# A change to a kernel

A Trainium2 kernel in Tile. Each change is traced through the code before it is run; then its result is given, and at the end why.

## The inputs

From the reference program:

~~~python
D_MODEL = 1024
BATCH = 1
SEQ = 256
DEPTH = 1
D_MIX = D_MODEL
D_MLSTM = D_MIX // 2
D_MOBA = D_MIX - D_MLSTM
MLSTM_HEADS = 4
MLSTM_HEAD_DIM = D_MLSTM // MLSTM_HEADS
MLSTM_CHUNK = 64
CONV_WIDTH = 4
MOBA_HEADS = 8
MOBA_HEAD_DIM = D_MOBA // MOBA_HEADS
MOBA_BLOCK = 256
MOBA_TOPK = 3
MOBA_Q_CHUNK = 32
N_GROUPS = 4
EXPERTS_PER_GROUP = 8
N_EXPERTS = N_GROUPS * EXPERTS_PER_GROUP
EXPERT_TOPK = 2
D_EXPERT = 512
MOE_ROW_BLOCK = 256
EPS = 1e-6
IN_COLS = 4 * D_MLSTM + 2 * MLSTM_HEADS + 3 * D_MOBA
kernel_name = 'hymba_mlstm_moba_hmoe_adaln'
_drawn_inputs = setup_inputs
def setup_inputs(seed: int = 0) -> dict:
    key = jax.random.key(seed)
    ks = jax.random.split(key, 24)
    f32 = jnp.float32
    def nrm(k, shape, sc):
        return sc * jax.random.normal(k, shape, f32)
    L = DEPTH
    x = nrm(ks[0], (BATCH, SEQ, D_MODEL), 1.0)
    c = nrm(ks[1], (BATCH, D_MODEL), 1.0)
    w_ada = nrm(ks[2], (L, D_MODEL, 6 * D_MODEL), 0.5 * D_MODEL ** -0.5)
    b_ada = nrm(ks[3], (L, 6 * D_MODEL), 0.02)
    g_norm1 = 1.0 + nrm(ks[4], (L, D_MODEL), 0.02)
    w_in = nrm(ks[5], (L, D_MODEL, IN_COLS), D_MODEL ** -0.5)
    w_conv = nrm(ks[6], (L, CONV_WIDTH, 2 * D_MLSTM), CONV_WIDTH ** -0.5)
    b_conv = nrm(ks[7], (L, 2 * D_MLSTM), 0.02)
    b_i = nrm(ks[8], (L, MLSTM_HEADS), 0.1)
    b_f = jnp.linspace(3.0, 6.0, MLSTM_HEADS, dtype=f32) + nrm(ks[9], (L, MLSTM_HEADS), 0.1)
    b_gates = jnp.concatenate([b_i, b_f], axis=-1)
    g_mlstm_head = 1.0 + nrm(ks[10], (L, D_MLSTM), 0.02)
    w_out = nrm(ks[11], (L, D_MIX, D_MODEL), D_MIX ** -0.5)
    g_norm2 = 1.0 + nrm(ks[12], (L, D_MODEL), 0.02)
    w_router_group = nrm(ks[13], (L, D_MODEL, N_GROUPS), D_MODEL ** -0.5)
    b_router_group = nrm(ks[14], (L, N_GROUPS), 0.01)
    w_router_expert = nrm(ks[15], (L, D_MODEL, N_EXPERTS), D_MODEL ** -0.5)
    b_router_expert = nrm(ks[16], (L, N_EXPERTS), 0.01)
    w_expert_gate = nrm(ks[17], (L, N_EXPERTS, D_MODEL, D_EXPERT), D_MODEL ** -0.5)
    w_expert_up = nrm(ks[18], (L, N_EXPERTS, D_MODEL, D_EXPERT), D_MODEL ** -0.5)
    w_expert_down = nrm(ks[19], (L, N_EXPERTS, D_EXPERT, D_MODEL), D_EXPERT ** -0.5)
    g_final = 1.0 + nrm(ks[20], (D_MODEL,), 0.02)
    return {'x': x, 'c': c, 'w_ada': w_ada, 'b_ada': b_ada, 'g_norm1': g_norm1, 'w_in': w_in,
            'w_conv': w_conv, 'b_conv': b_conv, 'b_gates': b_gates, 'g_mlstm_head': g_mlstm_head,
            'w_out': w_out, 'g_norm2': g_norm2, 'w_router_group': w_router_group,
            'b_router_group': b_router_group, 'w_router_expert': w_router_expert,
            'b_router_expert': b_router_expert, 'w_expert_gate': w_expert_gate,
            'w_expert_up': w_expert_up, 'w_expert_down': w_expert_down, 'g_final': g_final}
def setup_inputs(seed=0):
    import zlib
    import numpy as np
    out = dict(_drawn_inputs(seed))
    spreads = {}
    factors = {'b_ada': 2.911,
     'g_norm1': 8.0,
     'b_conv': 8.0,
     'g_mlstm_head': 8.0,
     'g_norm2': 6.048,
     'b_router_group': 8.0,
     'b_router_expert': 7.072,
     'g_final': 2.95}
    for name, (base, spread) in spreads.items():
        noise = np.random.default_rng([zlib.crc32(name.encode()), seed]).standard_normal(out[name].shape)
        drawn = base * np.exp(spread * noise) if base else spread * noise
        out[name] = __import__('jax').numpy.asarray(drawn.astype(out[name].dtype))
    for name, factor in factors.items():
        out[name] = (out[name] * factor).astype(out[name].dtype)
    return out
~~~

## The kernel

This version passes the check below. Parts that the changes do not touch are left out, as marked.

~~~python
import math
from contextlib import ExitStack
import concourse.bass as bass
import concourse.tile as tile
from concourse import mybir
from concourse.bass import ds
from concourse.masks import make_identity
from concourse._compat import with_exitstack
F32 = mybir.dt.float32
F32R = mybir.dt.float32r
BF16 = mybir.dt.bfloat16
I32 = mybir.dt.int32
# ... lines 13 to 16 left out
P = 128
D = 1024
S = 256
NT = 2
KC = 8
MH = 4
AH = 8
NE = 32
NG = 4
EPG = 8
DE = 512
SL = 32
EPS = 1e-6
BIG = 4096.0
NEG = -1.0e30
MAXB = S * 2 // SL
RING = 19
SLOT = 4 * 520
LOADS = """
    ga0 B1 B2 ga1 B3 A00 A01 ka0 A02 A03 ka1 va0 va1 qm0 A20 qm1 A21 A22 A23 km0 km1 vm0 vm1 A40 om0 A41 om1 A42 A43 W2 W3
    A30 A31 W0 A32 W1 A33 A50 A51 A52 A53
""".split()
PLAN = """
    scl:24 hs0:-2 hs1:-2 sb1:1 hs2:1 hs3:1 sb2:3 hs4:3 hs5:3 sb3:4 hs6:4 hs7:4 a00:4 a01:4 a02:6 a03:6 a04:9 a05:9
    a24:20 a25:21 a26:22 a27:23 a44:39 a45:40 a46:41 a47:42 a34:53 a35:54 a36:55 a37:56 a54:62 a55:63 a56:64 a57:64
    ldga0:-3 ldga1:-3 ldA00:-3 ldA01:-3 ldA02:-3 ldA03:-3 ldka0:-3 ldka1:-3 ldva0:-3 ldva1:-3 ldqm0:-3 ldqm1:2
    ldkm0:10 ldkm1:14 ldvm0:15 ldvm1:15 ldA20:-3 ldom0:19 ldom1:19 ldA21:4 ldA22:5 ldA23:5 ldA40:17 ldW2:22 ldW3:33
    ldA41:19 ldA42:20 ldW0:41 ldW1:42 ldA43:21 ldA30:37 ldA31:40 ldA32:41 ldA33:45 ldA50:49 ldA51:51 ldA52:53 ldA53:53
    gw0:5 gw1:6 ad0:13 shc:13 sbq:14 sbk:18 hf0:13 hf1:13 hf2:13 hf3:13 hf4:14 hf5:14 hf6:16 hf7:16 eq0:8 eq1:8 eq2:8
    eq3:8 bq0:17 bq1:17 bq2:17 bq3:17 ek0:18 ek1:18 ek2:18 ek3:18 eva0:24 eva1:24 vm1:33 gp0:18 gp1:20 glog:20 gcum:23
    grow:26 gcol:33 gs0:26 gs1:26 gs2:26 gs3:27 gs4:27 gs5:27 gs6:28 gs7:28 dec0:30 dec1:30 dec2:31 dec3:31 am0:20
    ae0:20 ap0:23 av0:25 ae1:20 ap1:24 av1:26 am2:22 ae2:22 ap2:25 av2:26 ae3:22 ap3:26 av3:28 an3:28 am4:23 ae4:23
    ap4:26 av4:29 ae5:23 ap5:28 av5:30 am6:27 ae6:27 ap6:30 av6:31 ae7:27 ap7:31 av7:32 an7:32 c0_3:32 c0_2:33 c0_1:33
    c0_0:33 c1_3:32 c1_2:33 c1_1:33 c1_0:33 c2_3:32 c2_2:33 c2_1:33 c2_0:33 c3_3:32 c3_2:33 c3_1:33 c3_0:33 c4_3:40
    c4_2:41 c4_1:41 c4_0:41 c5_3:40 c5_2:41 c5_1:41 c5_0:41 c6_3:40 c6_2:41 c6_1:41 c6_0:41 c7_3:40 c7_2:41 c7_1:41
    c7_0:41 silu:44 evm0:48 evm1:48 mn:56 mg0:57 mg1:57 hta:32 ms0:51 ms1:51 ms2:52 ms3:52 mp0:54 mp1:55 ht4:36 ht5:36
    ht6:38 ht7:38 ht0:61 ht1:62 ht2:63 ht3:64 row2:16 row5:60 ad2:26 pb1:53 ad4:50 sc2:50 ad3:58 sc3:58 ad5:64 tri:40
    a20:18 a21:19 a22:20 a23:21 a40:38 a41:39 a42:40 a43:41 a30:51 a31:52 a32:53 a33:54 a50:58 a51:59 a52:60 a53:61
    xta:55 xu0:71 xu1:70 xT0:71 xT1:71 lb:73 xq0:71 xq1:70 sqt:70 ldB1:-3 ldB2:-3 ldB3:-3 pb2:72 pd1:30 pd2:70
"""
PLAN = {k: int(v) for k, v in (w.split(":") for w in PLAN.split())}
ON_POOL_L = {s for s in range(72) if (s % 2 if 28 <= s < 64 else s % 3 == 2 and s < 66)}
ON_DVE_H = set()
ON_DVE_A = {0: range(6), 2: range(8), 4: range(6), 3: range(6), 5: range(6)}
@with_exitstack
def tile_hymba_layer(
    ctx: ExitStack,
    tc: tile.TileContext,
    x: bass.AP,
    c: bass.AP,
    w_ada: bass.AP,
    b_ada: bass.AP,
    g_norm1: bass.AP,
    w_in: bass.AP,
# ... lines 71 to 83 left out
    g_final: bass.AP,
    out: bass.AP,
    dbg=None,
):
    nc = tc.nc
    V, A, G, T = nc.vector, nc.scalar, nc.gpsimd, nc.tensor
    cp = ctx.enter_context(tc.tile_pool(name="cp", bufs=1))
    wk = ctx.enter_context(tc.tile_pool(name="wk", bufs=2))
    ring = ctx.enter_context(tc.tile_pool(name="ring", bufs=RING))
    def const(shape, name, dt=F32):
        return cp.tile(shape, dt, name=name, tag=name)
    def slot(name):
        return ring.tile([P, SLOT], F32, name=name, tag="w")
    def slot_r(name, b, n):
        return ring.tile([P, SLOT], F32R, name=name, tag="w")[:, :b * n].rearrange("p (b n) -> p b n", b=b)
    def slot3(name, b, n=None):
        n = n or 2048 // b
        return slot(name)[:, :b * n].rearrange("p (b n) -> p b n", b=b)
    ident = const([P, P], "ident")
    make_identity(nc, ident)
    ones = const([P, P], "ones")
    V.memset(ones, 1.0)
# ... lines 106 to 113 left out
    G.dma_start(pk[0:32, :], w_conv.rearrange("o j (r q) -> (o j r) q", q=P))
    G.dma_start(pk[32:40, :], rows(b_conv))
    G.dma_start(pk[40:44, :], rows(g_mlstm_head))
    G.dma_start(pk[44:52, :], rows(g_norm2))
# ... lines 118 to 123 left out
    G.dma_start(gbias, b_gates[0].partition_broadcast(P))
    G.dma_start(rbias[:, 0:NG], b_rg[0].partition_broadcast(P))
    G.dma_start(rbias[:, NG:36], b_re[0].partition_broadcast(P))
    G.dma_start(colp[:, 0, :], b_ada[0, 3 * D:4 * D].rearrange("(p j) -> p j", j=KC))
    G.dma_start(colp[:, 1, :], b_ada[0, 4 * D:5 * D].rearrange("(p j) -> p j", j=KC))
    G.dma_start(colp[:, 2, :], g_norm2[0].rearrange("(p j) -> p j", j=KC))
    G.dma_start(wrg, w_rg[0].rearrange("(p j) n -> p j n", j=KC))
    G.dma_start(wre, w_re[0].rearrange("(p j) n -> p j n", j=KC))
    tri_i = const([P, P], "tri_i")
    G.affine_select(out=tri_i, in_=ones, pattern=[[1, P]], compare_op=ALU.is_ge, fill=0.0,
# ... lines 134 to 136 left out
    G.affine_select(out=cmask, in_=cmask, pattern=[[-1, S]], compare_op=ALU.is_ge, fill=NEG,
# ... lines 138 to 140 left out
    wg = const([P, KC, 32], "wg")
    G.memset(wg, 0.0)
# ... lines 143 to 146 left out
    iot = const([P, SL], "iot")
    G.iota(iot, pattern=[[1, SL]], base=0, channel_multiplier=0, allow_small_or_imprecise_dtypes=True)
    rev = const([P, SL], "rev")
    V.tensor_scalar(rev, iot, -1.0, float(SL), op0=ALU.mult, op1=ALU.add)
    gate1 = cp.tile([P, D], F32, name="gate1", tag="gate1")
    gate2 = const([P, D], "gate2")
    hsel = gate1[0:MH, 0:MH * P].rearrange("p (h n) -> p h n", h=MH)
    V.memset(hsel, -1.0)
    G.affine_select(out=hsel, in_=hsel, pattern=[[1, MH], [0, P]], compare_op=ALU.is_equal, fill=0.0, base=0, channel_multiplier=-1)
# ... lines 156 to 166 left out
        A.activation(r, ss, AF.Sqrt, scale=1.0 / n, bias=eps)
        V.reciprocal(r, r)
        return r
    def rms_rstd(src, tb, junk, name):
        ss = wk.tile([P, 1], F32, name=name + "s", tag="ss")
        A.activation(junk, src[:, tb, :], AF.Square, accum_out=ss)
        return rstd_of(ss, D, name)
    def load_ada(sec, q):
        w = slot(f"wa{sec}_{q}")[:, :2 * D].rearrange("p (k n) -> p k n", k=2)
        nc.sync.dma_start(w, w_ada[0, q * 2 * P:(q + 1) * 2 * P, sec * D:(sec + 1) * D]
                          .rearrange("(k p) n -> p k n", p=P))
        AW[sec, q] = w
    AW, ACC, AP, ROWS = {}, {}, {}, {}
    csb = const([P, KC, 32], "csb")
    def ada_part(sec, t, g):
        if sec in (0, 1):
            return t.rearrange("p (j g m) -> p g j m", j=KC, g=4)[:, g]
        return t[:, g * S:(g + 1) * S]
    def ada_dve(sec, kc):
        w = AW[sec, kc // 2][:, kc % 2, :]
        if sec not in ACC:
            acc = ACC[sec] = wk.tile([P, D], F32, name=f"acc{sec}", tag="acc")
            V.tensor_scalar(acc, w, csil[:, kc:kc + 1], None, op0=ALU.mult)
        else:
            V.scalar_tensor_tensor(ACC[sec], w, csil[:, kc:kc + 1], ACC[sec], op0=ALU.mult, op1=ALU.add)
    def ada_mm(sec, kcs, first=True, last=True):
        if first:
            AP[sec] = bank(f"pa{sec}", (P, S))
        srcs = [(csb[:, kc, :], AW[sec, kc // 2][:, kc % 2, :]) for kc in kcs]
        if last and sec in ACC:
            srcs.append((ones[:, 0:32], ACC[sec]))
        for i, (a, b) in enumerate(srcs):
            for g in range(4):
                o = AP[sec][32 * g:32 * g + 32, :]
                if sec in (0, 1):
                    o = o.rearrange("p (j m) -> p j m", j=KC)
                T.matmul(o, a, ada_part(sec, b, g), start=first and i == 0, stop=last and i == len(srcs) - 1)
    def own_column(p, n, inner, dst, name):
        t = wk.tile([P, 32 * n], F32, name=name, tag="sm", bufs=3)
        if inner:
            V.tensor_tensor(t.rearrange("p (j m) -> p j m", j=n), p.rearrange("p (j m) -> p j m", j=n),
                            m32.unsqueeze(1).to_broadcast([P, n, 32]), op=ALU.mult)
            V.tensor_reduce(dst, t.rearrange("p (j m) -> p j m", j=n), axis=AX.X, op=ALU.add)
        else:
            V.tensor_tensor(t.rearrange("p (m j) -> p m j", j=n), p.rearrange("p (m j) -> p m j", j=n),
                            m32.unsqueeze(2).to_broadcast([P, 32, n]), op=ALU.mult)
            V.tensor_reduce(dst, t.rearrange("p (m j) -> p j m", j=n), axis=AX.X, op=ALU.add)
    BG = {}
    def ada_row(sec):
        bg = BG[sec] = wk.tile([P, S], F32, name=f"bg{sec}", tag="bg", bufs=1)
        G.memset(bg, 0.0)
        G.dma_start(bg.rearrange("(g i) n -> g i n", g=4)[:, 0, :],
                    b_ada[0, sec * D:(sec + 1) * D].rearrange("(g n) -> g n", g=4))
    def ada_rows(sec):
        r = ROWS[sec] = wk.tile([P, S], F32, name=f"rows{sec}", tag="rows", bufs=1)
        V.tensor_tensor(r, AP[sec], BG[sec], op=ALU.add)
    dram = ctx.enter_context(tc.tile_pool(name="dram", bufs=2, space=bass.MemoryType.DRAM))
    def ada_out(sec):
        BG[sec] = dram.tile([4, S], F32, name=f"gd{sec}", tag="gd")
        G.dma_start(BG[sec], ROWS[sec].rearrange("(g i) n -> g i n", g=4)[:, 0, :])
    def ada_bcast(sec, dst):
        G.dma_start(dst, BG[sec].rearrange("g n -> (g n)").partition_broadcast(P))
    SB = {}
    def load_scale1(b):
        SB[b] = slot3(f"wb{b}", KC)
        nc.sync.dma_start(SB[b], w_ada[0, :, D + b * S:D + (b + 1) * S].rearrange("(k p) n -> p k n", p=P))
# ... lines 233 to 244 left out
    for tb in range(NT):
# ... lines 246 to 249 left out
    with tc.manual_schedule(engines={mybir.EngineType.DVE, mybir.EngineType.Activation}):
# ... lines 251 to 254 left out
        for tb in range(NT):
            r = rstd_of(ssq[:, tb:tb + 1], D, f"r1_{tb}")
            V.tensor_scalar(xn[:, tb, :], x1[:, tb, :], r, None, op0=ALU.mult)
        A.activation(csil, ckt, AF.Silu)
        V.tensor_copy(csb, csil.unsqueeze(2).to_broadcast([P, KC, 32]))
# ... lines 260 to 274 left out
            kc = 2 * k2 + k
            for tb in range(NT):
                T.transpose(p[:, k, tb * P:(tb + 1) * P], xn[:, tb, kc * P:(kc + 1) * P], ident)
        A.activation(xnT[:, 2 * k2:2 * k2 + 2, :], p, AF.Copy)
    pkt = bank("pkt", (P, 56))
    T.transpose(pkt, pa_, ident[:56, :56])
    A.activation(col[:, 0:56], pkt, AF.Copy)
    scale1(0)
    LA, NB = 3, 4
    hH = slot_r("hH", KC, S)
    hL = slot_r("hL", KC, S)
    WI, PJ, WS = {}, {}, {}
    CH = {"ga": (2048, 520, True), "ka": (2568, 512, True), "va": (3080, 512, False), "qm": (0, 512, True),
          "km": (512, 512, True), "vm": (1024, 512, False), "om": (1536, 512, False)}
    ORDER = list(CH)
    steps = [(c, kc) for c in ORDER for kc in range(KC)]
    steps += [((h, half), kc) for half in (1, 0) for h in range(2) for kc in range(4 * half, 4 * half + 4)]
    NSTEP = len(steps)
    def load_in(c, h):
        c0, n, _ = CH[c]
        w = slot(f"wi_{c}{h}")[:, :4 * n].rearrange("p (k n) -> p k n", k=4)
        nc.sync.dma_start(w, w_in[0, h * 512:(h + 1) * 512, c0:c0 + n].rearrange("(k p) n -> p k n", p=P))
        WI[c, h] = w
    def w_of(c, kc):
        if isinstance(c, tuple):
            return WO[kc // 2][:, kc % 2, c[0] * 512:(c[0] + 1) * 512]
        n = CH[c][1]
        return WI[c, kc // 4][:, kc % 4, n - 512:n]
# ... lines 303 to 306 left out
    def split(s):
        c, kc = steps[s]
        src = w_of(c, kc)
        hi = wk.tile([P, 512], F32R, name=f"wh{s}", tag="wh", bufs=NB)
        lo = wk.tile([P, 512], F32R, name=f"wl{s}", tag="wl", bufs=NB)
        if s in ON_DVE_H:
            V.tensor_copy(hi, src)
        else:
            A.activation(hi, src, AF.Copy)
        (G if s in ON_POOL_L else V).tensor_tensor(lo, src, hi.bitcast(F32), op=ALU.subtract)
        WS[s] = hi, lo
    def mm3(p, aH, aL, bH, bL, first, last):
        T.matmul(p, aH, bH, start=first, stop=False)
        T.matmul(p, aH, bL, start=False, stop=False)
        T.matmul(p, aL, bH, start=False, stop=last)
    def step(s):
# ... lines 323 to 339 left out
        if CH[c][2]:
# ... lines 341 to 361 left out
    def shift_cols():
        own_column(AP[0], KC, True, sh1, "d0")
        V.tensor_tensor(sh1, sh1, bsh1, op=ALU.add)
        V.tensor_copy(shb, sh1.unsqueeze(2).to_broadcast([P, KC, 32]))
# ... lines 366 to 385 left out
    vv = lazy(lambda: slot("vv"))
    hh = lazy(lambda: slot3("hh", NT))
    cvb = lazy(lambda: slot3("cvb", 8))
    def va(tb):
        return vv()[:, tb * 512:(tb + 1) * 512]
    def vm():
        return vv()[:, 1024:1024 + NT * MH * 129].rearrange("p (t h n) -> p t h n", t=NT, h=MH)
    def evac_q(fb):
        A.activation(qka()[:, fb, :], PJ["ga"][fb // 2][:, fb % 2, :], AF.Copy)
    def evac_k(fb):
        A.activation(qka()[:, 4 + fb, :], PJ["ka"][fb // 2][:, fb % 2, :], AF.Identity, bias=pbias[:, 1, fb:fb + 1])
    def bias_q(fb):
        V.tensor_scalar(qka()[:, fb, :], qka()[:, fb, :], pbias[:, 0, fb:fb + 1], None, op0=ALU.add)
    def evac_va(tb):
        A.activation(va(tb), PJ["va"][tb], AF.Copy)
    def evac_vm(tb):
        A.activation(vm()[:, tb, :, 0:128], PJ["vm"][tb].rearrange("p (h d) -> p h d", h=MH), AF.Copy)
    rsum = const([P, NT, AH], "rsum")
    rr = const([P, NT, AH], "rr")
    SC, PT, PV, SM = {}, {}, {}, {}
# ... lines 406 to 408 left out
        for tb in range(NT):
# ... lines 410 to 417 left out
        for tb in range(NT):
# ... lines 419 to 423 left out
        for tb in range(NT):
# ... lines 425 to 434 left out
    def attn_pv(h):
# ... lines 436 to 439 left out
        T.matmul(pv[:, h % 4, 0, :], PT[h][:, 0, :], va(0)[:, vs], start=True, stop=True)
        T.matmul(pv[:, h % 4, 1, :], PT[h][:, 1, :], va(0)[:, vs], start=True, stop=False)
        T.matmul(pv[:, h % 4, 1, :], PT[h][:, 2, :], va(1)[:, vs], start=False, stop=True)
    def attn_norm(h):
        pv = PV[0]
        if h % 4 == 3:
            V.reciprocal(rr[:, :, h - 3:h + 1], rsum[:, :, h - 3:h + 1])
            for tb in range(NT):
                c0 = 512 + 64 * (h - 3)
                V.tensor_tensor(hh()[:, tb, c0:c0 + 256].rearrange("p (h d) -> p h d", d=64), pv[:, :, tb, :],
                                rr[:, tb, h - 3:h + 1].unsqueeze(2).to_broadcast([P, 4, 64]), op=ALU.mult)
    gt = const([P, NT, 8], "gt")
    lf = const([P, NT, MH], "lf")
    la = const([P, NT, MH], "la")
    fcum = const([P, NT, MH], "fcum")
    am = const([P, NT, MH], "am")
    emt = const([P, NT, MH], "emt")
    mx = [g[0:MH, 512:512 + P + S] for g in (gate1, gate2)]
    for m in mx:
        G.memset(m[:, 0:P], 0.0)
    def gate_w(h):
        G.tensor_copy(wg[:, 4 * h:4 * h + 4, 0:8], WI["ga", h][:, :, 0:8])
    GS = {}
    def gate_rows8():
        p = bank("pgr", (P, S))
        for kc in range(KC):
            g = kc % 4
            T.matmul(p[32 * g:32 * g + 32, :], wg[:, kc, :], xnT[:, kc, :], start=kc < 4, stop=kc >= 4)
        GS[0] = wk.tile([P, S], F32, name="gsr", tag="sm", bufs=3)
        A.activation(GS[0], p, AF.Copy)
    def gate_proj():
        p = bank("pg", (P, NT, 8))
        for tb in range(NT):
            T.matmul(p[:, tb, :], GS[0][:, tb * P:(tb + 1) * P], m32[:, 0:8], start=True, stop=True)
        V.tensor_tensor(gt, p, gbias.unsqueeze(1).to_broadcast([P, NT, 8]), op=ALU.add)
    def gate_logs():
        A.activation(la, gt[:, :, 4:8], AF.Abs)
        A.activation(la, la, AF.Exp, scale=-1.0)
        A.activation(la, la, AF.Ln, bias=one1)
        V.scalar_tensor_tensor(lf, gt[:, :, 4:8], 0.0, la, op0=ALU.min, op1=ALU.subtract)
    def gate_cum():
        pf = bank("pf", (P, NT, MH))
        T.matmul(pf[:, 0, :], tri_i, lf[:, 0, :], start=True, stop=True)
        T.matmul(pf[:, 1, :], tri_i, lf[:, 1, :], start=True, stop=False)
        T.matmul(pf[:, 1, :], ones, lf[:, 0, :], start=False, stop=True)
        V.tensor_copy(fcum, pf)
        V.tensor_tensor(am, gt[:, :, 0:4], fcum, op=ALU.subtract)
    def gate_rows():
        pa = bank("pa", (MH, S))
        for tb in range(NT):
# ... lines 490 to 495 left out
    def gate_cols():
        pm = bank("pm", (P, NT, MH))
        for tb in range(NT):
            T.transpose(pm[:, tb, :], mT[:, tb * P:(tb + 1) * P], ident[:MH, :MH])
        V.tensor_tensor(emt, pm, fcum, op=ALU.add)
        A.activation(emt, emt, AF.Exp, scale=-1.0)
    def conv_src(f):
        return PJ["qm" if f < 4 else "km"][(f % 4) // 2][:, f % 2, :]
# ... lines 504 to 512 left out
    def mlstm_decay(h):
# ... lines 514 to 516 left out
        V.tensor_scalar(st[:, 0:S], bc, am[:, 0, h:h + 1], 0.0, op0=ALU.add, op1=ALU.min)
        V.tensor_scalar(st[:, S:], bc[:, P:], am[:, 1, h:h + 1], 0.0, op0=ALU.add, op1=ALU.min)
        A.activation(st, st, AF.Exp)
        for o in (0, S):
            G.affine_select(out=st[:, o:o + P], in_=st[:, o:o + P], pattern=[[1, P]], compare_op=ALU.is_ge,
                            fill=0.0, base=0, channel_multiplier=-1)
    def mlstm_scores(h):
        sp = bank(f"sp{h}", (P, S + P))
        T.matmul(sp[:, 0:S], cvb()[:, 4 + h, 0:P], cvb()[:, h, :], start=True, stop=True)
        T.matmul(sp[:, S:], cvb()[:, 4 + h, P:], cvb()[:, h, P:], start=True, stop=True)
        V.scalar_tensor_tensor(ST[h], sp, 128.0 ** -0.5, ST[h], op0=ALU.mult, op1=ALU.mult)
    dn = const([P, NT, MH], "dn")
    nq = const([P, NT, MH], "nq")
    def mlstm_pv(tb):
        pn = bank(f"pn{tb}", (P, 3, 129)), bank(f"pm{tb}", (P, 1, 129))
        for h in range(MH):
            o = pn[h // 3][:, h % 3, :]
            if tb == 0:
                T.matmul(o, ST[h][:, 0:P], vm()[:, 0, h, :], start=True, stop=True)
            else:
                T.matmul(o, ST[h][:, P:S], vm()[:, 0, h, :], start=True, stop=False)
                T.matmul(o, ST[h][:, S:], vm()[:, 1, h, :], start=False, stop=True)
        for i, hs in enumerate((slice(0, 3), slice(3, 4))):
            d = hh()[:, tb, 0:512].rearrange("p (h d) -> p h d", h=MH)[:, hs]
            A.activation(d, pn[i][:, :, 0:P], AF.Copy)
            A.activation(dn[:, tb, hs], pn[i][:, :, P], AF.Abs)
        for h in range(MH):
            sq = wk.tile([P, P], F32, name=f"sq{tb}{h}", tag="sm", bufs=3)
            A.activation(sq, hh()[:, tb, h * P:(h + 1) * P], AF.Square, accum_out=nq[:, tb, h:h + 1])
    def mlstm_norm():
        V.tensor_tensor(dn, dn, emt, op=ALU.max)
        V.reciprocal(dn, dn)
        V.tensor_tensor(nq, nq, dn, op=ALU.mult)
        V.tensor_tensor(nq, nq, dn, op=ALU.mult)
        r = wk.tile([P, NT, MH], F32, name="rh", tag="rh")
        A.activation(r, nq, AF.Sqrt, scale=1.0 / 128, bias=eps)
        V.reciprocal(r, r)
        V.tensor_tensor(r, r, dn, op=ALU.mult)
        for tb in range(NT):
            d = hh()[:, tb, 0:512].rearrange("p (h d) -> p h d", h=MH)
            V.tensor_tensor(d, d, r[:, tb, :].unsqueeze(2).to_broadcast([P, MH, P]), op=ALU.mult)
# ... lines 558 to 565 left out
    def hT_block(kc):
        p = bank(f"ht{kc}", (P, S))
        for tb in range(NT):
# ... lines 569 to 577 left out
    def router_scaled(v):
        for w, n in ((wrs[:, :, 0:NG], wrg), (wrs[:, :, NG:36], wre)):
            V.tensor_tensor(w, n, v.unsqueeze(2).to_broadcast(list(n.shape)), op=ALU.mult)
# ... lines 581 to 590 left out
    def logit_bias():
        p = bank("cb", (P, 36))
        T.matmul(p, ones, cbs, start=True, stop=True)
        V.tensor_tensor(cb, p, rbias, op=ALU.add)
# ... lines 595 to 628 left out
    def strict_tri():
        t = cmask[:, 0:P]
        G.affine_select(out=t, in_=ones, pattern=[[1, P]], compare_op=ALU.is_gt, fill=0.0, base=0,
                        channel_multiplier=-1)
        G.tensor_copy(tri_b, t)
        G.tensor_copy(ones_b, ones)
    ops, ops_names = [], []
    def op(name, lo, hi, preds, f, *a):
        assert all(p in ops_names for p in preds.split()), (name, preds)
# ... lines 638 to 645 left out
    op("gw0", 2, 7, "ldga0", gate_w, 0)
    op("gw1", 2, 9, "ldga1", gate_w, 1)
    for kc in ON_DVE_A.get(0, ()):
        op(f"a0{kc}", -LA, 20, f"ldA0{kc // 2}", ada_dve, 0, kc)
    op("ad0", 0, 20, "ldA03", ada_mm, 0, [kc for kc in range(KC) if kc not in ON_DVE_A.get(0, ())])
# ... lines 651 to 661 left out
    for tb in range(NT):
        op(f"eva{tb}", 24, 28, "", evac_va, tb)
    op("vm1", 16, 47, "eva1", lambda: G.memset(vm()[:, :, :, 128:129], 1.0))
# ... lines 665 to 668 left out
    op("grow", 16, 50, "gcum", gate_rows)
    for i in range(8):
        op(f"gs{i}", 16, 50, f"gs{i - 1}" if i else "grow", gate_scan, i)
    op("gcol", 16, 50, "gs7", gate_cols)
    for h in range(MH):
# ... lines 674 to 687 left out
    for tb in range(NT):
        op(f"evm{tb}", 48, 52, "vm1", evac_vm, tb)
    for h in range(MH):
        op(f"ms{h}", 40, 60, f"silu dec{h}", mlstm_scores, h)
    for tb in range(NT):
        op(f"mp{tb}", 48, 62, "ms0 ms1 ms2 ms3 evm0 evm1 gcol" + (" mp0" if tb else ""), mlstm_pv, tb)
    op("mn", 48, 64, "mp1", mlstm_norm)
    for tb in range(NT):
        op(f"mg{tb}", 56, 64, "mn", mlstm_gate, tb)
    op("hta", 30, 56, "", hT_alloc)
    for kc in (4, 5, 6, 7, 0, 1, 2, 3):
        op(f"ht{kc}", 30, 52 + kc if kc > 3 else 64 + kc, "hta " + ("mg0 mg1" if kc < 4 else f"an{3 if kc < 6 else 7}"),
           hT_block, kc)
    op("scl", -LA, 30, "", small_cols)
    op("row2", 0, 60, "shc", ada_row, 2)
    for sec in (2, 4, 3, 5):
        for i, kc in enumerate(ON_DVE_A.get(sec, ())):
            op(f"a{sec}{kc}", 16, 71, f"ldA{sec}{kc // 2}", ada_dve, sec, kc)
    def gate_row(sec):
        ada_mm(sec, [kc for kc in range(KC) if kc not in ON_DVE_A.get(sec, ())])
        ada_rows(sec)
    op("ad2", 16, 68, "row2 ldA23", gate_row, 2)
    op("row5", 16, 71, "ad2", ada_row, 5)
    op("pd1", 16, 68, "ad2", ada_out, 2)
    op("pb1", 16, 68, "pd1 gcol ms0 ms1 ms2 ms3", lambda: ada_bcast(2, gate1))
    op("ad4", 16, 70, "ldA43", ada_mm, 4, [kc for kc in range(KC) if kc not in ON_DVE_A.get(4, ())])
    op("sc2", 16, 70, "ad4", scale2)
    op("ad3", 16, 70, "ldA33", ada_mm, 3, [kc for kc in range(KC) if kc not in ON_DVE_A.get(3, ())])
    op("sc3", 16, 71, "ad3 sc2", shift2)
    op("ad5", 16, 72, "ldA53 row5 pb1", gate_row, 5)
    op("pd2", 16, 72, "ad5", ada_out, 5)
    op("pb2", 16, 72, "pd2 gcol ms0 ms1 ms2 ms3", lambda: ada_bcast(5, gate2))
    op("tri", 16, 74, "ae7", strict_tri)
    op("lb", 16, 73, "sc3", logit_bias)
    op("xta", 40, 70, "", lambda: xt.update(T=slot3("x1T", KC)))
    for tb in range(NT):
        op(f"xu{tb}", 68, 71, "pb1", x1_add, tb, 0)
        op(f"xq{tb}", 68, 71, f"xu{tb}", x1_sq, tb, 0)
    op("sqt", 68, 72, "xq1", sqrt_table)
# ... lines 727 to 741 left out
    def acc_mm(tb, h, lhsT, rhs, start=False, stop=False, cols=slice(0, 512)):
        T.matmul(acc2[tb, h][:, cols], lhsT, rhs, start=start, stop=stop, skip_group_check=True)
    def acc_init(tb, h):
        acc2[tb, h] = bank(f"acc2{tb}{h}", tag="pj")
        acc_mm(tb, h, ident, x1[:, tb, h * 512:(h + 1) * 512], start=True)
# ... lines 747 to 749 left out
    def bc(ap, n):
        return ap.unsqueeze(2).to_broadcast([P, NT, n])
# ... lines 752 to 757 left out
    def ranked(src, m, n, name):
        e = tmp([NT, n], name + "e")
        for tb in range(NT):
            V.scalar_tensor_tensor(e[:, tb], src[:, tb], m[:, tb:tb + 1], rev[:, SL - n:SL], op0=ALU.is_equal,
                                   op1=ALU.mult)
        k = tmp([NT], name + "k")
        V.tensor_reduce(k, e, axis=AX.X, op=ALU.max)
        return e, k
    def add_max(dst, a, b, m):
        for tb in range(NT):
            V.tensor_tensor_reduce(dst[:, tb], a[:, tb], b[:, tb], 1.0, NEG, op0=ALU.add, op1=ALU.max,
                                   accum_out=m[:, tb:tb + 1])
    def one_hot(e0):
        oh = wk.tile([P, NT, 4, SL], F32, name=f"oh{e0}", tag="wl", bufs=NB)
        i0 = iot.unsqueeze(1).to_broadcast([P, 4, SL])
        for tb in range(NT):
            V.tensor_tensor(oh[:, tb], i0, pos[:, tb, e0:e0 + 4].unsqueeze(2).to_broadcast([P, 4, SL]),
                            op=ALU.is_equal)
        return oh
    def one_hot_w(e0, oh):
        ow = wk.tile([P, NT, 4, SL], F32, name=f"ow{e0}", tag="wh", bufs=NB)
        for tb in range(NT):
            G.tensor_tensor(ow[:, tb], oh[:, tb], gg[:, tb, e0:e0 + 4].unsqueeze(2).to_broadcast([P, 4, SL]),
                            op=ALU.mult)
        return ow
    def gather(oh, n, name, nb=1):
        xg = wk.tile([P, KC, n], F32, name=f"xg{name}", tag="k2")
# ... lines 785 to 789 left out
        for i in range(2):
            js = slice(4 * i, 4 * i + 4)
            src = p[i] if nb == 2 else p[0][:, js]
            V.tensor_tensor(xg[:, js], src, s2[:, js].unsqueeze(2).to_broadcast([P, 4, n]), op=ALU.mult)
            V.tensor_tensor(xg[:, js], xg[:, js], sh2[:, js].unsqueeze(2).to_broadcast([P, 4, n]), op=ALU.add)
        return xg
    def pair(e, oh):
        return gather(lambda tb: oh[:, tb, e % 4:e % 4 + 2, :].rearrange("p a b -> p (a b)"), 2 * SL, f"{e}", 1 if e else 2)
# ... lines 798 to 800 left out
    with tc.manual_schedule(engines={ET.PE, ET.DVE, ET.Activation}):
# ... lines 802 to 811 left out
        xn2 = slot("xn2")[:, :2048].rearrange("p (t j q) -> p t j q", t=NT, j=KC)
        V.tensor_tensor(ss, ss2[:, :, 0], ss2[:, :, 1], op=ALU.add)
        r = rstd_of(ss, D, "r2")
        for tb in range(NT):
# ... lines 816 to 826 left out
        V.tensor_reduce(gm, lgg, axis=AX.X, op=ALU.max)
        eg_, kg = ranked(lgg, gm, NG, "fg")
        gone = tmp([NT, NG], "gone")
        for tb in range(NT):
# ... lines 831 to 837 left out
        add_max(grouped(el), grouped(lge), gone.unsqueeze(3).to_broadcast([P, NT, NG, EPG]), m1)
# ... lines 839 to 841 left out
        for tb in range(NT):
# ... lines 843 to 845 left out
        V.tensor_tensor(oh1, e1, bc(k1, NE), op=ALU.is_equal)
        e2, k2 = ranked(el2, m2, NE, "f2")
        am2 = const([P, NT, NE], "am2", BF16)
        for tb in range(NT):
# ... lines 850 to 865 left out
        V.tensor_tensor(ge, lgg, bc(gm, NG), op=ALU.subtract)
        A.activation(ge, ge, AF.Exp)
        gw = tmp([NT], "gw")
        V.tensor_reduce(gw, ge, axis=AX.X, op=ALU.add)
# ... lines 870 to 878 left out
        V.tensor_tensor(oh2, e2, bc(k2, NE), op=ALU.is_equal)
# ... lines 880 to 883 left out
        V.tensor_tensor(gg, gg, g2, op=ALU.add)
        pieces(79)
    NM = S // SL - 1
    thr = tmp([NM], "thr")
    V.tensor_scalar(thr, iot[:, 0:NM], float(SL), float(SL), op0=ALU.mult, op1=ALU.add)
# ... lines 889 to 891 left out
    V.tensor_tensor(over, cnt.unsqueeze(2).to_broadcast([P, NE, NM]), thr.unsqueeze(1).to_broadcast([P, NE, NM]),
                    op=ALU.is_gt)
    extra = const([P, NE], "extra")
    V.tensor_reduce(extra, over, axis=AX.X, op=ALU.add)
    nblk = tmp([1], "nblk")
    V.tensor_reduce(nblk, extra, axis=AX.X, op=ALU.add)
    nblk_i = const([1, 1], "nblk_i", I32)
    V.tensor_copy(nblk_i, nblk[0:1, :])
    def gate_up(pgu, xg, wt, j, u):
        for g in range(4):
            T.matmul(pgu[32 * g:32 * g + 32, u * P:(u + 1) * P], xg[:, j, :], wt[:, g * P:(g + 1) * P],
                     start=j == 0 and u == 0, stop=j == KC - 1, skip_group_check=True)
    def act_h(pgu, name):
        sg = wk.tile([P, P], F32, name=f"sg{name}", tag="st", bufs=4)
        A.activation(sg, pgu[:, 0:P], AF.Silu)
        hm = wk.tile([P, P], F32, name=f"hm{name}", tag="st", bufs=4)
        V.tensor_tensor(hm, sg, pgu[:, P:2 * P], op=ALU.mult)
        ph = bank(f"ph{name}", [P, P])
        T.transpose(ph, hm, ident)
# ... lines 911 to 919 stand in the diff
            V.tensor_tensor(y4[r0:r0 + 32, g * S:(g + 1) * S], py[32 * g:32 * g + 32, :],
                            gate2[r0:r0 + 32, g * S:(g + 1) * S], op=ALU.mult)
    def weights_T(ow, name):
        pw = bank(f"pw{name}", [P, S])
        for tb in range(NT):
            T.transpose(pw[:, tb * P:(tb + 1) * P], ow[:, tb].rearrange("p a b -> p (a b)"), ident)
        owt = wk.tile([P, S], F32, name=f"owt{name}", tag="PT", bufs=4)
        A.activation(owt, pw, AF.Copy)
        return owt
    eg = w_eg[0].rearrange("e (p j) f -> e p j f", j=KC)
    eu = w_eu[0].rearrange("e (p j) f -> e p j f", j=KC)
# ... lines 931 to 937 stand in the diff
            st = 1
            while st < NE:
                cb = wk.tile([P, NE], F32, name=f"ov_{st}", tag="ova", bufs=2)
                V.tensor_copy(cb[:, 0:st], ca[:, 0:st])
                V.tensor_tensor(cb[:, st:], ca[:, st:], ca[:, :NE - st], op=ALU.add)
                ca, st = cb, st * 2
            eb = wk.tile([P, MAXB], F32, name="ov_eb", tag="oveb", bufs=1)
            sb = wk.tile([P, MAXB], F32, name="ov_sb", tag="ovsb", bufs=1)
            ei = wk.tile([1, MAXB], I32, name="ov_ei", tag="ovei", bufs=1)
            le = wk.tile([P, MAXB, NE // 2], F32, name="ov_le", tag="sm", bufs=3)
            e2 = wk.tile([P, MAXB], F32, name="ov_e2", tag="ove2", bufs=1)
            for half in range(2):
                hs = slice(half * NE // 2, (half + 1) * NE // 2)
                V.tensor_tensor(le, ca[:, hs].unsqueeze(1).to_broadcast([P, MAXB, NE // 2]),
                                iot[:, 0:MAXB].unsqueeze(2).to_broadcast([P, MAXB, NE // 2]), op=ALU.is_le)
# ... lines 953 to 955 left out
                V.tensor_tensor(le, le, extra[:, hs].unsqueeze(1).to_broadcast([P, MAXB, NE // 2]), op=ALU.mult)
# ... lines 957 to 960 left out
            V.tensor_scalar(sb, sb, 1.0, float(SL), op0=ALU.add, op1=ALU.mult)
            V.tensor_scalar(eb, eb, float(NE - 1), None, op0=ALU.min)
            V.tensor_copy(ei, eb[0:1, :])
            with tc.For_i(0, n, 1) as i:
                er = nc.values_load(ei[0:1, ds(i, 1)], engines=[mybir.EngineType.SP], min_val=0, max_val=NE - 1)
                pe_ = wk.tile([P, 2, NT], F32, name="ov_pe", tag="ovpe", bufs=1)
                jk = wk.tile([P, 3, NE], F32, name="ov_jk", tag="sm", bufs=3)
                xoh = wk.tile([P, NT, SL], F32, name="ov_oh", tag="sm", bufs=3)
                xow = wk.tile([P, NT, SL], F32, name="ov_ow", tag="PT", bufs=4)
                V.tensor_scalar(jk[:, 0, :], iot, eb[:, ds(i, 1)], None, op0=ALU.is_equal)
                for tb in range(NT):
                    V.tensor_tensor(jk[:, 1, :], jk[:, 0, :], pos[:, tb, :], op=ALU.mult)
                    V.tensor_reduce(pe_[:, 0, tb:tb + 1], jk[:, 1, :], axis=AX.X, op=ALU.add)
                    V.tensor_tensor(jk[:, 2, :], jk[:, 0, :], gg[:, tb, :], op=ALU.mult)
                    V.tensor_reduce(pe_[:, 1, tb:tb + 1], jk[:, 2, :], axis=AX.X, op=ALU.add)
                V.tensor_scalar(pe_[:, 0, :], pe_[:, 0, :], sb[:, ds(i, 1)], None, op0=ALU.subtract)
                for tb in range(NT):
                    V.tensor_scalar(xoh[:, tb, :], iot, pe_[:, 0, tb:tb + 1], None, op0=ALU.is_equal)
                    V.tensor_scalar(xow[:, tb, :], xoh[:, tb, :], pe_[:, 1, tb:tb + 1], None, op0=ALU.mult)
# ... lines 980 to 996 stand in the diff
                for tb in range(NT):
                    T.transpose(pw[:, tb * P:(tb + 1) * P], xow[:, tb, :], ident)
                owt = wk.tile([SL, S], F32, name="owt_ov", tag="PT", bufs=4)
                A.activation(owt, pw, AF.Copy)
                for tb in range(NT):
                    for h in range(2):
                        acc_mm(tb, h, owt[:, tb * P:(tb + 1) * P], y1[0:SL, h * 512:(h + 1) * 512])
    WT = {}
    def load_expert(e):
        t = []
        for h in range(2):
            for u, src in enumerate((eg, eu)):
                w = slot(f"we{e}_{u}{h}")[:, :2048].rearrange("p (j f) -> p j f", j=4)
                nc.sync.dma_start(w, src[e, :, 4 * h:4 * h + 4, :])
                t.append(w)
        for h in range(2):
            if e < NE - 1:
                w = slot(f"wd{e}_{h}")[:, :2048].rearrange("p (k n) -> p k n", k=2)
                nc.sync.dma_start(w, ed[e, :, 2 * h:2 * h + 2, :])
            else:
                w = slot3(f"wd{e}_{h}", 4)
                for ks in (slice(0, 4),) if h == 0 else (slice(0, 3), slice(3, 4)):
                    nc.sync.dma_start(w[:, ks, :], ed[e, :, ks, h * 512:(h + 1) * 512])
# ... lines 1020 to 1022 left out
        for i in range(len(WT), min(e + 1, NE)):
            load_expert(i)
    gfin = cp.tile([P, D], F32, name="gfin", tag="gate1")
    y4 = yl = None
    LAST = NE - 1
    for e in range(LAST):
        load_until(e)
        if e % 4 == 0:
            oh = ohn if e else oh
            ow = one_hot_w(e, oh)
        if e % 2 == 0:
            xg2 = xgn
        if e == 18:
            grow = wk.tile([1, D], F32, name="grow", tag="acc")
            G.dma_start(grow, g_final.unsqueeze(0))
        if e == 20:
            for h in range(2):
                p = bank(f"pgf{h}")
                T.matmul(p, ones[0:1, :], grow[:, h * 512:(h + 1) * 512], start=True, stop=True)
                A.activation(gfin[:, h * 512:(h + 1) * 512], p, AF.Copy)
        xg = xg2[:, :, (e % 2) * SL:(e % 2 + 1) * SL]
        wt = WT[e]
        if e % 4 == 0:
            y4 = wk.tile([P, D], F32, name=f"y4_{e}", tag="acc")
        if e == LAST - 1:
            V.memset(y4[96:128, :], 0.0)
        if e % 4 == 3:
            owt = weights_T(ow, f"{e}")
        pgu = bank(f"pgu{e}", [P, S])
        for i in range(4):
            for j in range(4):
                gate_up(pgu, xg, wt[i][:, j, :], 4 * (i // 2) + j, i % 2)
        if e % 4 == 3:
            ohn = one_hot(e + 1)
        if e % 2:
            xgn = pair(e + 1, ohn if e % 4 == 3 else oh)
        ht = act_h(pgu, f"{e}")
        py = bank(f"py{e}", [P, S])
        for f in range(4):
            down(py, ht, wt[4 + f // 2][:, f % 2, :], f, f == 0, f == 3)
        evac_y(y4, py, 32 * (e % 4))
        if e % 4 == 3:
# ... lines 1065 to 1071 stand in the diff
    wt = WT[e]
    owt = weights_T(ow, f"{e}")
    owl = wk.tile([P, NT, 4, SL], F32, name="owl", tag="wh", bufs=NB)
    V.tensor_copy(owl, ow[:, :, 3, :].unsqueeze(2).to_broadcast([P, NT, 4, SL]))
    pw = bank("pwl", [P, S])
    for tb in range(NT):
        T.transpose(pw[:, tb * P:(tb + 1) * P], owl[:, tb].rearrange("p a b -> p (a b)"), ident)
    owz = slot3("owz", 4, S)
    G.memset(owz, 0.0)
# ... lines 1081 to 1083 left out
    for g in range(4):
        A.activation(g2r[32 * g:32 * g + 32, :], gate2[32 * g:32 * g + 32, g * S:(g + 1) * S], AF.Copy)
    xg = xg2[:, :, SL:2 * SL]
    outv = out.rearrange("b (t p) d -> p (b t) d", p=P)
    def acc_prev(tb, h):
        acc_mm(tb, h, owt[:, tb * P:(tb + 1) * P], y4[:, h * 512:(h + 1) * 512])
    with tc.manual_schedule(engines={ET.PE, ET.DVE, ET.Activation}):
        pgu = bank(f"pgu{e}", [P, S])
        for i in range(4):
            for j in range(4):
                gate_up(pgu, xg, wt[i][:, j, :], 4 * (i // 2) + j, i % 2)
            if i:
                acc_prev((i - 1) // 2, (i - 1) % 2)
        ht = act_h(pgu, f"{e}")
        acc_prev(1, 1)
        A.activation(ss[:, 0:1], ht[:, 0:1], AF.Sqrt, scale=0.0, bias=eps)
        yl = wk.tile([P, S], F32, name="yl", tag="st", bufs=4)
        sq2 = wk.tile([P, 2 * NT], F32, name="fs", tag="fs")
        xf = [wk.tile([P, 512], F32, name=f"xf{tb}", tag="wh", bufs=NB) for tb in range(NT)]
# ... lines 1103 to 1107 left out
        def down_half(h):
            py = bank(f"py{e}{h}", [P, S])
            for f in range(4):
                for g in (2 * h, 2 * h + 1):
                    T.matmul(py[32 * g:32 * g + 32, :], ht[:, 32 * f:32 * f + 32],
                             wt[4 + h][:, f, (g % 2) * S:(g % 2 + 1) * S], start=f == 0, stop=f == 3,
                             skip_group_check=True)
            hs = slice(64 * h, 64 * h + 64)
            V.tensor_tensor(yl[hs], py[hs], g2r[hs], op=ALU.mult)
        def acc_last(tb, h):
            hs = slice(64 * h, 64 * h + 64)
            for g in (2 * h, 2 * h + 1):
                acc_mm(tb, h, owz[hs, g, tb * P:(tb + 1) * P], yl[hs], stop=True,
# ... lines 1121 to 1129 left out
        V.tensor_scalar(sq2[:, 0:NT], sq2[:, 0:NT], 1.0 / D, EPS, op0=ALU.mult, op1=ALU.add)
        rs = wk.tile([P, NT], F32, name="frs", tag="rs")
        def early(tb):
            V.tensor_tensor(xf[tb], acc2[tb, 0], gfin[:, 0:512], op=ALU.mult)
        early(0)
        for tb in range(NT):
            square(tb, 1)
            A.activation(rs[:, tb:tb + 1], sq2[:, NT + tb:NT + tb + 1], AF.Sqrt, scale=1.0 / D, bias=sq2[:, tb:tb + 1])
        for tb in range(NT):
            V.reciprocal(rs[:, tb:tb + 1], rs[:, tb:tb + 1])
            y = wk.tile([P, 512], F32, name=f"yo{tb}", tag="wl", bufs=NB)
            V.scalar_tensor_tensor(y, acc2[tb, 1], rs[:, tb:tb + 1], gfin[:, 512:1024], op0=ALU.mult, op1=ALU.mult)
# ... lines 1142 to 1144 left out
            A.activation(xf[tb], xf[tb], AF.Copy, scale=rs[:, tb:tb + 1])
            finish(tb, 0, xf[tb])
_INS = ["x", "c", "w_ada", "b_ada", "g_norm1", "w_in", "w_conv", "b_conv", "b_gates", "g_mlstm_head", "w_out",
        "g_norm2", "w_router_group", "b_router_group", "w_router_expert", "b_router_expert", "w_expert_gate",
        "w_expert_up", "w_expert_down", "g_final"]
_OUTS = [((1, S, D), "float32")]
def kernel(**inputs):
    import numpy as _np
    import concourse.bacc as _bacc
    import concourse.tile as _tile
    from concourse import mybir as _mybir
    from concourse.bass_utils import run_bass_kernel_spmd as _run
    nc = _bacc.Bacc("TRN2", target_bir_lowering=False, num_devices=1, dynamic_dma_scratch_size=4096)
    arrays, args = {}, []
    for name in _INS:
        a = _np.ascontiguousarray(inputs[name])
        arrays[f"in_{name}_dram"] = a
        args.append(nc.dram_tensor(f"in_{name}_dram", a.shape, _mybir.dt.from_np(a.dtype), kind="ExternalInput").ap())
    for i, (shape, dtype) in enumerate(_OUTS):
        dt = _mybir.dt.from_np(_np.dtype(dtype))
        args.append(nc.dram_tensor(f"out_{i}_dram", shape, dt, kind="ExternalOutput").ap())
    with _tile.TileContext(nc, schedule_with_timeline_sim=True) as tc:
        tile_hymba_layer(tc, *args)
    r = _run(nc, [arrays], core_ids=[0])
    return r.results[0]["out_0_dram"]
~~~

## The check

Each version is built for the chip and then run in the instruction-level simulator with its race detector on. The run must end, and the outputs must be finite and agree with the reference within bounds. A version can fail by a data race, a semaphore race, a deadlock, NaN or inf, wrong values, a read of memory that it has not written, or a refusal by the build. The simulator fills memory that was never written with NaN and refuses most reads of bytes that still belong to an earlier tile. Tile gives a tile its slot at its first write; tiles of one tag take their slots in the order in which the code first writes them, while other ready work may be reordered; a deadlock over slots is found when the kernel is built. The race detector takes semaphore waits and drains, with what follows from them, as order. Queue order serves between TensorE's matmuls and transposes, except in the row-tile case below; on another engine it does not order a compute instruction's write after an earlier compute instruction's read, whatever the distance. It also counts as data races, when nothing orders them, two engines on one PSUM bank and 32-partition quadrant, reads included; two matmuls from different row tiles of one tiling mode into one bank and quadrant; and two Pool instructions in which different Q7 cores both read or both write the same 16 partitions, the cores being counted from each operand's start partition. A wait on an engine's compute instruction covers its earlier compute instructions. Most reads of SBUF or PSUM bytes last written under another tensor's name are refused, padding included.

## Change 1, to the kernel above

~~~diff
--- before.py
+++ after.py
@@ -911,9 +911,10 @@
         ht = wk.tile([P, P], F32, name=f"ht{name}", tag="st", bufs=4)
         V.tensor_copy(ht, ph)
         return ht
-    def down(py, ht, wt, f, first, last):
-        for g in range(4):
-            T.matmul(py[32 * g:32 * g + 32, :], ht[:, 32 * f:32 * f + 32], wt[:, g * S:(g + 1) * S],
+    def down(py, ht, wt, f, first, last, gs=range(4)):
+        for g in gs:
+            c0 = (g - gs[0]) * S
+            T.matmul(py[32 * g:32 * g + 32, :], ht[:, 32 * f:32 * f + 32], wt[:, c0:c0 + S],
                      start=first, stop=last, skip_group_check=True)
     def evac_y(y4, py, r0):
         for g in range(4):
@@ -931,7 +932,6 @@
     ed = w_ed[0].rearrange("e (k p) n -> e p k n", p=P)
     def overflow():
         n = nc.values_load(nblk_i[0:1, 0:1], min_val=0, max_val=MAXB - 1)
-        wb = slot("wov")
         with tc.If(n > 0):
             ca = wk.tile([P, NE], F32, name="ov_a", tag="ova", bufs=2)
             V.tensor_copy(ca, extra)
@@ -980,17 +980,17 @@
                 xg = gather(lambda tb: xoh[:, tb, :], SL, "ov")
                 pgu = bank("pgu_ov", [P, S])
                 for j in range(KC):
-                    h0 = (j % 2) * 1024
-                    wt = [wb[:, h0:h0 + 512], wb[:, h0 + 512:h0 + 1024]]
                     for u, src in enumerate((eg, eu)):
-                        nc.sync.dma_start(wt[u], src[ds(er, 1), :, j, :].rearrange("e p f -> (e p) f"))
-                        gate_up(pgu, xg, wt[u], j, u)
+                        w = wk.tile([P, 512], F32, name=f"ov_w{u}{j}", tag=("wh", "wl")[u], bufs=NB)
+                        nc.sync.dma_start(w, src[ds(er, 1), :, j, :].rearrange("e p f -> (e p) f"))
+                        gate_up(pgu, xg, w, j, u)
                 ht = act_h(pgu, "ov")
                 py = bank("py_ov", [P, S])
                 for f in range(4):
-                    w = wb[:, (f % 2) * 1024:(f % 2 + 1) * 1024]
-                    nc.sync.dma_start(w, ed[ds(er, 1), :, f, :].rearrange("e p n -> (e p) n"))
-                    down(py, ht, w, f, f == 0, f == 3)
+                    for h in range(2):
+                        w = wk.tile([P, 512], F32, name=f"ov_d{f}{h}", tag=("wh", "wl")[h], bufs=NB)
+                        nc.sync.dma_start(w, ed[ds(er, 1), :, f, h * 512:(h + 1) * 512].rearrange("e p n -> (e p) n"))
+                        down(py, ht, w, f, f == 0, f == 3, (2 * h, 2 * h + 1))
                 y1 = wk.tile([P, D], F32, name="y_ov", tag="acc")
                 evac_y(y1, py, 0)
                 pw = bank("pw_ov", [SL, S])
@@ -1065,7 +1065,7 @@
             for tb in range(NT):
                 for h in range(2):
                     acc_mm(tb, h, owt[:, tb * P:(tb + 1) * P], y4[:, h * 512:(h + 1) * 512])
-        if e == LAST - 2:
+        if e == LAST - 3:
             load_until(LAST)
             overflow()
     e = LAST
~~~

### Trace

1. The diff, hunk by hunk.
 - `down` gains `gs=range(4)` and computes `c0 = (g - gs[0]) * S` for the weight columns. It touches `py` quadrants and a weight tile.
 - `overflow` loses `wb = slot("wov")`, one slot of ring tag "w".
 - Gate/up weights move to `ov_w{u}{j}`, [P,512] F32, tag "wh" for u=0 and "wl" for u=1, bufs 4.
 - Down weights move to `ov_d{f}{h}`, [P,512] F32, same two tags, with one DMA per half row.
 - The trigger goes from `e == LAST - 2` (29) to `e == LAST - 3` (28), which moves `load_until(LAST)` and the whole `overflow()`.

2. `down`, old callers. The loop calls `down(py, ht, wt[4 + f // 2][:, f % 2, :], f, f == 0, f == 3)`. With `range(4)`, `gs[0]` is 0, so c0 = 0, 256, 512, 768, as before. Nothing changes for experts 0 to 30, and expert 31 uses `down_half`.

3. `down`, new callers. For h=0, gs=(0,1) gives c0 = 0 and 256; for h=1, gs=(2,3) gives g-2 = 0 and 1, so again 0 and 256. The tile is 512 wide, so 256:512 is in bounds. Quadrants 2 and 3 receive columns 512 to 1023 of `ed`, the same products as before.
 Does the changed order upset `start`? Each quadrant sees f=0,1,2,3 in order, with start only at f=0. The Trainium skill's PSUM page states that a `first_mm` clears the whole bank only on the quadrants written, so a start on quadrant 2 after quadrant 0 was started leaves quadrant 0's bits. All are full-K TensorE writes with different column groups, so they are not different row tiles. Sums are intact.

4. The DMA sources. `ed[ds(er, 1), :, f, h * 512:(h + 1) * 512]` is [1,128,512], and "e p n -> (e p) n" gives [128,512], matching the tile. The e extent is 1, so its stride is irrelevant to the merge. The last index is f=3, h=1: columns 512:1024 of 1024. `src[ds(er, 1), :, j, :]` is [1,128,512], and "e p f -> (e p) f" gives [128,512]. Source and tile are both F32, so no cast is asked of the SP queue, which could not do one. `er` is loaded on SP, where these DMAs issue.

5. First writes of the new tiles. Each `w` is fully written by its DMA before `gate_up` reads 0:512 in four slices of P, or `down` reads two slices of S. No byte is read unwritten or under another name. Both matmul operands are F32, as `xg` and `ht` are. Tag "wh" already holds [P,512] F32R at 4 bytes per element, so the slot size of 2048 bytes does not grow.

6. Slots of "wh" during the loop, at the end of e=28. `one_hot_w(28, oh)` made `ow28` in "wh" at e=28; it is read at the end by `weights_T(ow, ...)` and `owl`. It holds one slot, leaving three.
 Per trip, "wh" takes ov_w00..ov_w07 (8), then ov_d00, ov_d10, ov_d20, ov_d30 (4): 12 tiles over three slots. ov_w00, 01, 02 take them; ov_w03 needs ov_w00's release, given by its four matmuls on j=0, which depend only on `xg` and that weight. A middle trip, ov_d00, needs a gate tile read before `act_h`. ov_d30 needs ov_d00, whose two matmuls are behind `ht`. No release depends on a later tile.
 Would the fourth tile be forced onto `ow28`'s slot? Slots come from the free pool, so a live tile's slot is not the one waited for.

7. Slots of "wl". `ohn = one_hot(28)` was written at e=27 and is `oh` at e=28. At e=29 `xgn = pair(e + 1, ohn if e % 4 == 3 else oh)` still reads it. In the old position, after e=29's body, that reader was past; now `oh28` is alive across the loop. That is one slot, leaving three for 12 tiles, which drain as in step 6. Its bytes are not taken, because the read at e=29 holds the release. `one_hot(32)` is never reached, since e=31 is outside the loop.

8. Across loop trips. Trip 2's ov_w00 may reuse a slot last read by trip 1's `down`. The back edge is a drain with an all-engine barrier by default, and Tile emits the waits within a trip. The former manual reuse of `wb` halves is gone; nothing else waited on that name.

9. The ring, the tightest count. At e=28 `load_until(LAST)` finds `len(WT)` = 29 and loads experts 29, 30 and 31. Each takes 4 gate/up slots and 2 down slots: 18 slots before the block. The first trigger point loaded only 30 and 31 (12), plus `wov`.
 Can expert 31's last load wait on expert 29's matmuls, which stand behind the block? That would close a cycle if the block had to follow that load: the block is one unit, and 29's readers follow it in code. RING = 19. Expert 28's six slots end with its `down` calls, which precede the trigger. `xn2 = slot("xn2")` is the normalised token tile, and the gathers most plausibly read it; it then stays live through `pair(30)` at e=29 and the overflow gather. That is 18 + 1 = 19, exactly RING. With `wov` kept it would be 20, so the deleted slot is what makes the earlier position fit.

10. Other ring residents. The printed slots `hh`, `vv`, `cvb`, `x1T`, `hH` and `hL` belong to the mixing and routing phases, finished before experts. `owz` is first written after the expert loop, when 29 and 30 have been consumed. Lines 785 to 789 (gather) and some declarations are left out; a further long-lived ring tile there cannot be excluded from print, but no printed line shows one.

11. Tag "acc", two slots. `y4_28` was written at e=28 by `evac_y(y4, py, 0)` and stays live; `y4_24` was last read by e=27's `acc_mm`. `y1` takes that slot. `grow` from e=18 has long been read at e=20. The count is two of two.

12. Tag "k2", two slots. At e=28 `xg2` holds the pair 28/29, still needed at e=29. `xgn` is the same tile, since `pair(30)` runs only at e=29. The overflow `xg` takes the other slot, ends with its `gate_up`, and `pair(30)` can then take it.

13. PSUM and accumulators. The expert banks of e=28 are evacuated, and `acc2` stays open with `start` only in `acc_init`; overflow adds with neither start nor stop. Adding between expert groups 24..27 and 28..31 only reorders an fp32 sum. `nblk_i`, `extra`, `pos`, `gg` and `gate2` are all ready well before e=28.

14. Weighing. The arithmetic and shapes close (steps 2 to 5), the rotating weight tiles drain with three free slots per tag (steps 6 and 7), and "acc" and "k2" fit. The riskiest new access is expert 31's load in front of the block; it closes on `RING = 19` against 18 weights and `xn2`, with `slot("wov")` removed. The remaining doubt is a hidden ring tenant, which could be a slot deadlock at build. The forecast is a pass.

Verdict before the run: it passes the check (chance of passing: 79 in 100).

### Result

The version deadlocked.

~~~text
DeadlockException: Deadlock detected!
Tile owz_6220 (needed by I-6221, InstMemset from kernel.py::1080) is waiting for a slot of tag 'w' of pool 'ring' (bufs=19); all of that tag's slots are held by wd29_0_5705, wd29_1_5707, wd30_0_5717, wd30_1_5719, wd31_0_5729, wd31_1_5731, we29_00_5697, we29_01_5701, we29_10_5699, we29_11_5703, we30_00_5709, we30_01_5713, we30_10_5711, we30_11_5715, we31_00_5721, we31_01_5725, we31_10_5723, we31_11_5727, xn2_2075.
Tile ov_w00_5848 (needed by I-5748, BassTileConditionalBlock from kernel.py::935) is waiting for a slot of tag 'wh' of pool 'wk' (bufs=4); only 1 of that tag's slots is held (by ow28_5599), but this control-flow block can't start until as many are free as its body uses.
If the tiles on a line above must be live at the same time, raise bufs= for their tag or give some of them another tag.
  line 1166, in kernel: with _tile.TileContext(nc, schedule_with_timeline_sim=True) as tc:
~~~

## Trying a fix

The message's second line is the root: the block at line 935 waits for `ov_w00_5848` in "wh" although only `ow28_5599` is held. As the message puts it, this block can't start until as many slots of "wh" are free as its body uses. Twelve separate tiles per trip rotate over `bufs=NB`, which is 4, so the body uses four and only three are free. `ow28` is read by `weights_T` and `owl` after the block: a cycle. Making `ov_w{u}{j}` and `ov_d{f}{h}` fresh tiles set this off. "wl" has the same slip with `oh28`, read by `pair(30)`. In the ring, `owz_6220` only follows, since expert 29's readers stand behind the block. A repair can cap the body at three slots per tag. Trigger 29 would still leave `ow28` live, and new tags would cost space; two reused tiles per tag suffice.

~~~diff
--- before.py
+++ after.py
@@ -979,8 +979,10 @@
                     V.tensor_scalar(xow[:, tb, :], xoh[:, tb, :], pe_[:, 1, tb:tb + 1], None, op0=ALU.mult)
                 xg = gather(lambda tb: xoh[:, tb, :], SL, "ov")
+                wb = [[wk.tile([P, 512], F32, name=f"ov_w{u}{k}", tag=("wh", "wl")[u], bufs=NB) for k in range(2)]
+                      for u in range(2)]
                 pgu = bank("pgu_ov", [P, S])
                 for j in range(KC):
                     for u, src in enumerate((eg, eu)):
-                        w = wk.tile([P, 512], F32, name=f"ov_w{u}{j}", tag=("wh", "wl")[u], bufs=NB)
+                        w = wb[u][j % 2]
                         nc.sync.dma_start(w, src[ds(er, 1), :, j, :].rearrange("e p f -> (e p) f"))
                         gate_up(pgu, xg, w, j, u)
@@ -989,5 +991,5 @@
                 for f in range(4):
                     for h in range(2):
-                        w = wk.tile([P, 512], F32, name=f"ov_d{f}{h}", tag=("wh", "wl")[h], bufs=NB)
+                        w = wb[h][f % 2]
                         nc.sync.dma_start(w, ed[ds(er, 1), :, f, h * 512:(h + 1) * 512].rearrange("e p n -> (e p) n"))
                         down(py, ht, w, f, f == 0, f == 3, (2 * h, 2 * h + 1))
~~~

The body now uses two slots of "wh" and two of "wl", against three free in each, so the block can start and expert 29's readers then free ring slots for `owz`. No SBUF is added. Each reload waits for the matmuls that read the same tile, as the halves of `wb` did before. The risk is another tag that is full at expert 28, or a left-out tenant of the ring; "k2" and "acc" count to two of two. Chance of passing: 87 in 100.

The patched version passed the check.

The run confirms that two reused tiles per tag let the kernel build and pass the check; the patched version was not run on a chip. That the "wl" count would also have stopped the build was not tested alone. The patch cures the fault and adds no order beyond the reuse of tiles. It gives up the rotation over more than two weight tiles per tag that change 1 wrote. The earlier trigger, the removed ring slot and the half-row loads stay.

## Why change 1 failed

The deciding rule is the message's own: a control-flow block "can't start until as many are free as its body uses". The language's account of `tc.If`, scheduled as a discrete unit, fits it.

The cycle is closed by `owl`, a reader of `ow28` that itself has tag "wh" and is first written after the block's tiles. Before the change, `wb = slot("wov")` kept these weights out of both tags.

On a chip. The build stops while the instructions are being ordered, so no program exists and nothing reaches a chip.

The trace in hindsight. Step 6 failed. It counted `ow28` and three free slots correctly, then let the body's 12 tiles drain over three slots. It assumed that a block may start with fewer slots than its body uses and recycle them inside. It named `owl` as a reader of `ow28`, but took no account of `owl` being itself a later tile of the same tag. Its closing line, that "a live tile's slot is not the one waited for", is false here: the block needs all four slots, so it waits for that one too. Step 14 carries the error into the forecast with "the rotating weight tiles drain with three free slots per tag".

Step 7 repeats the assumption for "wl" with `oh28`. The message does not list that tag, and no run tested it alone.

Step 13 speaks of a reordered sum, but the change does not move the overflow's additions: at either trigger they come after the group 24..27 and before the group 28..31. This has no part in the fault.

Step 9's ring count of 19 is confirmed by the message's list of holders. Step 10 places `owz` after experts 29 and 30 are consumed; the message shows its memset already asking for a slot while all three experts hold theirs. That wait ends once the block can start and expert 29's slots are freed, as the passing run of the patched version bears out with the ring unchanged. Moving the trigger from `LAST - 2` is not the cause: `ow28` is live at both positions, and the patched version keeps the move.

To carry over. When tiles inside a `tc.If` body move to a rotating tag, count the body's slots, capped at `bufs`, against those free with every tile live across the block, and check whether such a tile's release depends on work that cannot come before the block, such as the first write of a later tile of that tag.
